# A change to a kernel

A Trainium2 kernel in Tile. Each change is traced through the code before it is run; then its result is given, and at the end why.

## The inputs

From the reference program:

~~~python
D_MODEL = 1024
BATCH = 1
SEQ = 1024
DEPTH = 1
GRID_W = 64
N_HEADS = 8
HEAD_DIM = 64
ATTN_WIDTH = N_HEADS * HEAD_DIM
CONV_WIDTH = D_MODEL // 2
CONV_K = 3
WIN_ROWS_MAX = 8
WIN_COLS = 16
Q_COL_BLOCK = 16
KEY_COL_SPAN = 32
D_FF = 4 * D_MODEL
EPS = 1e-6
NEG_INF = -1e30
PROJ_SPLITS = [ATTN_WIDTH, ATTN_WIDTH, ATTN_WIDTH, CONV_WIDTH, CONV_WIDTH, CONV_WIDTH, D_MODEL]
PROJ_WIDTH = 3 * ATTN_WIDTH + 3 * CONV_WIDTH + 2 * D_MODEL
kernel_name = "hybrid_natten2d_shortconv_gated_encoder"
_drawn_inputs = setup_inputs
def setup_inputs(seed: int = 0) -> dict:
    key = jax.random.key(seed)
    ks = jax.random.split(key, 16)
    f32 = jnp.float32
    def nrm(k, shape, scale):
        return jax.random.normal(k, shape, f32) * scale
    return {
        "x": nrm(ks[0], (BATCH, SEQ, D_MODEL), 1.0),
        "norm1_g": 1.0 + nrm(ks[1], (DEPTH, D_MODEL), 0.02),
        "w_in": nrm(ks[2], (DEPTH, D_MODEL, PROJ_WIDTH), D_MODEL ** -0.5),
        "q_norm_g": 1.0 + nrm(ks[3], (DEPTH, HEAD_DIM), 0.02),
        "k_norm_g": 1.0 + nrm(ks[4], (DEPTH, HEAD_DIM), 0.02),
        "rpb": nrm(ks[5], (DEPTH, N_HEADS, 2 * WIN_ROWS_MAX - 1, 2 * WIN_COLS - 1), 0.5),
        "conv_w": nrm(ks[6], (DEPTH, CONV_K, CONV_WIDTH), CONV_K ** -0.5),
        "w_attn_branch": nrm(ks[7], (DEPTH, ATTN_WIDTH, D_MODEL), ATTN_WIDTH ** -0.5),
        "w_conv_branch": nrm(ks[8], (DEPTH, CONV_WIDTH, D_MODEL), CONV_WIDTH ** -0.5),
        "w_o": nrm(ks[9], (DEPTH, D_MODEL, D_MODEL), D_MODEL ** -0.5),
        "norm2_g": 1.0 + nrm(ks[10], (DEPTH, D_MODEL), 0.02),
        "w_mlp_in": nrm(ks[11], (DEPTH, D_MODEL, D_FF), D_MODEL ** -0.5),
        "w_mlp_out": nrm(ks[12], (DEPTH, D_FF, D_MODEL), D_FF ** -0.5),
    }
def setup_inputs(seed=0):
    import zlib
    import numpy as np
    out = dict(_drawn_inputs(seed))
    spreads = {}
    factors = {'norm1_g': 2.842, 'q_norm_g': 22.906, 'k_norm_g': 28.354, 'norm2_g': 12.19, 'rpb': 34.065}
    for name, (base, spread) in spreads.items():
        noise = np.random.default_rng([zlib.crc32(name.encode()), seed]).standard_normal(out[name].shape)
        drawn = base * np.exp(spread * noise) if base else spread * noise
        out[name] = __import__('jax').numpy.asarray(drawn.astype(out[name].dtype))
    for name, factor in factors.items():
        out[name] = (out[name] * factor).astype(out[name].dtype)
    return out
~~~

## The kernel

This version passes the check below. Parts that the changes do not touch are left out, as marked.

~~~python
from contextlib import ExitStack
from itertools import islice
import numpy as np
import concourse.bass as bass
import concourse.tile as tile
from concourse import mybir
from concourse._compat import with_exitstack
F32 = mybir.dt.float32
F16 = mybir.dt.float16
BF16 = mybir.dt.bfloat16
I32 = mybir.dt.int32
AF = mybir.ActivationFunctionType
OP = mybir.AluOpType
AX = mybir.AxisListType.X
D = 1024
S = 1024
H = 8
HD = 64
FF = 4096
EPS = 1e-6
NEG = -1e30
EXP = 0x7F800000
def plan():
    def block(w, groups, per=2, tiles=8, first=0):
        return [(w, first + k, per, groups) for k in range(0, tiles, per)]
# ... lines 26 to 41 left out
def encoder_block(ctx: ExitStack, tc: tile.TileContext, x, weights, cols, gqk, rel, masks, out):
    nc = tc.nc
    V, A, G, T, SP = nc.vector, nc.scalar, nc.gpsimd, nc.tensor, nc.sync
    base = ctx.enter_context(tc.tile_pool(name="base", bufs=1))
    rawp = ctx.enter_context(tc.tile_pool(name="rawp", bufs=5))
    wsp = ctx.enter_context(tc.tile_pool(name="wsp", bufs=2))
    dram = ctx.enter_context(tc.tile_pool(name="dram", bufs=1, space=bass.MemoryType.DRAM))
    psum = ctx.enter_context(tc.tile_pool(name="psum", bufs=2, space=bass.MemoryType.PSUM))
    ctx.enter_context(tc.manual_schedule())
    banks = {"d": 3, "s": 3, "o": 2}
    def bank(tag):
        return psum.tile([128, 512], F32, name="ps_" + tag, tag=tag, bufs=banks[tag])
    def bank16(tag):
        return psum.tile([128, 1024], F16, name="ps16_" + tag, tag=tag, bufs=banks[tag])
    rc = [0]
    def anybank():
        rc[0] += 1
        return bank("dsodsods"[rc[0] % 8])
    sc = base.tile([128, 512], F32, name="sc")
    sci = sc.bitcast(I32)
    area = {"keep": [0, 0, 144], "prep": [144, 144, 240], "tmp": [240, 240, 512]}
    def cols_of(kind, n):
        a = area[kind]
        if a[1] + n > a[2]:
            assert kind != "keep"
            a[1] = a[0]
        a[1] += n
        return slice(a[1] - n, a[1])
    def keep(n=1):
        return cols_of("keep", n)
    def tmp(n=1):
        return cols_of("tmp", n)
    def at(c, i, n=1):
        return slice(c.start + i, c.start + i + n)
    def mul(a, b, out=None):
        out = out or tmp(a.stop - a.start)
        V.tensor_tensor(sc[:, out], sc[:, a], sc[:, b], op=OP.mult)
        return out
    def pow2(mx, top, s, inv, floor=True, more=0):
        if floor:
            V.tensor_scalar(sc[:, mx], sc[:, mx], 1e-30, None, op0=OP.max)
            yield
        V.tensor_scalar(sci[:, inv], sci[:, mx], EXP, None, op0=OP.bitwise_and)
        yield
        V.tensor_scalar(sci[:, s], sci[:, inv], -1.0, float((254 + top) << 23), op0=OP.mult, op1=OP.add)
        V.tensor_scalar(sci[:, inv], sci[:, inv], 1.0, float(-(top + more) * (1 << 23)), op0=OP.mult, op1=OP.add)
        yield
    fg, bg = [], []
    WAIT = "w"
    def advance(g):
        try:
            return next(g) or True
        except StopIteration:
            return False
    def step(n=1):
        for _ in range(n):
            for g in list(fg):
                if not advance(g):
                    fg.remove(g)
    def tick(n=1):
        for _ in range(n):
            i = 0
            while i < len(bg):
                r = advance(bg[i])
                if not r:
                    bg.pop(i)
                elif r == WAIT and side[0]:
                    i += 1
                else:
                    break
    def drain():
        while fg:
            step()
    def flush():
        forced[0] = True
        while bg:
            tick()
            step()
        forced[0] = False
    late, units, forced, side = [], [0], [False], [False]
    work = [0]
    def apart(mark, n=3, of=units):
        while of[0] < mark + n and not forced[0]:
            yield WAIT
    def built(*chs):
        forced[0] = True
        while not all(ch.split for ch in chs):
            tick()
            step()
        forced[0] = False
    ones, turn = base.tile([128, 132], BF16, name="ones"), [0]
    V.memset(ones, 1.0)
    def ones_col():
        turn[0] = (turn[0] + 1) % 4
        return ones[:, 128 + turn[0]:129 + turn[0]]
    def all_sum(a, out, bk, floor, lag=1):
        T.matmul(bk[:, 0:1], ones[:, 0:128], a, start=True, stop=True)
        yield
        yield from apart(units[0], lag)
        V.tensor_scalar(sc[:, out], bk[:, 0:1], floor, None, op0=OP.max)
        yield
# ... lines 143 to 155 left out
    def settle():
        while late:
            late.pop(0)()
    wpool = {"ws": wsp}
    loads, loaded, done, vhome = [], [0], [0], []
    def load_into(t, ch, p):
        m = ch.widths[p][0] * ch.widths[p][1]
        SP.dma_start(t, bass.AP(tensor=weights.tensor, offset=weights.offset + ch.offs[p], ap=[[m, 128], [1, m]]))
    def load_upto(n):
        while loaded[0] < min(n, len(loads)):
            ch, p = loads[loaded[0]]
            loaded[0] += 1
            t = rawp.tile([128, 1024], F32, name="raw")
            load_into(t[:, :ch.widths[p][0] * ch.widths[p][1]], ch, p)
            ch.raw.append(t)
    class Chunk:
        def __init__(self, kind, widths, tag, rows, half, more):
            self.kind, self.bank = kind, {"V": "o", "Q": "o", "K": "s", "C": "d"}.get(kind)
            self.tag, self.rows, self.widths, self.more = tag, rows, widths, more
            self.offs = []
            self.raw, self.ready, self.half, self.pool = [], more > 0, half, () if half is None else (1,)
            self.split = False
        def prep(self):
# ... lines 179 to 183 left out
            if self.kind in "QKCG":
                self.parts = wsp.tile([128, 2, tot], F16, name="w16_ws", tag="ws")
# ... lines 186 to 194 left out
                yield from apart(units[0], 2 if self.kind == "Q" else 3)
                yield from all_sum(c, b, bank(self.bank) if self.bank else anybank(), 1e-36)
                yield from pow2_half(b, 14, s, self.inv, more=self.more)
            else:
# ... lines 199 to 204 left out
            if self.half is not None:
                if not self.half:
                    vhome.append(wsp.tile([128, 2, 2, tot], F16, name="w16_v", tag="ws"))
                self.parts = vhome[0][:, self.half]
            elif self.kind not in "QKCG":
                self.parts = wpool[self.tag].tile([128, 2, tot], F16, name="w16_" + self.tag, tag=self.tag)
# ... lines 211 to 217 left out
            for it in todo + [None]:
# ... lines 219 to 229 left out
                if it:
                    p, parts, f = it
                    if p in self.pool:
                        scaled[p] = w1p.tile([128, 1024], F32, name="scaled", bufs=1)
# ... lines 234 to 242 left out
        def largest(self, rm, a, b):
# ... lines 244 to 258 left out
            if self.kind != "V":
                yield from apart(units[0], 3 if self.kind != "O" else 1 + (self is cO[1]))
            yield from all_sum(c, b, bank(self.bank) if self.bank else anybank(), 1e-30, self.kind != "V")
    def push(*chunks):
        for ch in chunks:
            bg.append(ch.prep())
# ... lines 265 to 269 left out
    for (kind, j), pieces in plan():
# ... lines 271 to 274 left out
        for p, (k, w) in enumerate(ch.widths):
            ch.offs.append(offset)
            if kind != "X" and (kind, j) != ("1", 0):
                loads.append((ch, p))
            offset += 128 * k * w
# ... lines 280 to 283 left out
    cQ, cK = chunks["Q", 0], chunks["K", 0]
    cG.bank = cA[0].bank = cB[0].bank = "d"
    pqk, pln = ExitStack(), ExitStack()
    wqk = pqk.enter_context(tc.tile_pool(name="pqk", bufs=2, side="right"))
    w1p = pln.enter_context(tc.tile_pool(name="pln", bufs=2, side="right"))
    xt = base.tile([128, 8, D], F32, name="xt", tag="Q")
    u16 = base.tile([128, 4, 2, D], F16, name="u16", tag="K")
    def load_x(b):
        SP.dma_start(xt[:, b], x[b * 128:(b + 1) * 128, :])
    gq = wqk.tile([128, 2, HD], F32, name="gq", bufs=1)
# ... lines 294 to 308 left out
    idi = w1p.tile([128, 128], I32, name="idi", bufs=1)
    ident = w1p.tile([128, 128], F16, name="ident", bufs=1)
    G.iota(idi, pattern=[[1, 128]], base=0, channel_multiplier=-1)
    V.tensor_scalar(ident, idi, 0.0, None, op0=OP.is_equal)
    UT = base.tile([128, 2, 8, S], F16, name="uT", tag="U")
    VT = base.tile([128, 8, 2, 512], F16, name="vT", tag="V")
    def gain(g, top, s, inv):
        m = tmp()
        V.tensor_reduce(sc[:, m], g, axis=AX, op=OP.max, apply_absolute_value=True)
        yield
        V.tensor_scalar(sc[:, m], sc[:, m], 2.0 ** -20, None, op0=OP.max)
        yield
        yield from pow2(m, top, s, inv, floor=False)
# ... lines 322 to 335 left out
    def pow2_half(ss, top, s, inv, more=0):
        V.tensor_scalar(sci[:, ss], sci[:, ss], EXP, None, op0=OP.bitwise_and)
        yield
        V.tensor_scalar(sci[:, ss], sci[:, ss], 1.0, float(1 << 23), op0=OP.mult, op1=OP.add)
        yield
        V.tensor_scalar(sci[:, ss], sci[:, ss], 1, EXP, op0=OP.logical_shift_right, op1=OP.bitwise_and)
        yield
        V.tensor_scalar(sci[:, s], sci[:, ss], -1.0, float((190 + top) << 23), op0=OP.mult, op1=OP.add)
        V.tensor_scalar(sci[:, inv], sci[:, ss], 1.0, float((64 - top - more) << 23), op0=OP.mult, op1=OP.add)
        yield
    def norm(xin, sq, u, y):
        ss = tmp()
        A.activation(sq, xin, AF.Square, accum_out=sc[:, ss])
        yield
        yield from rstd(ss, D, y, 9)
        A.activation(u[:, 0], xin, AF.Copy, scale=sc[:, y])
        yield
        V.scalar_tensor_tensor(u[:, 1], xin, sc[:, y], u[:, 0], op0=OP.mult, op1=OP.subtract)
    def ln_trans(u16, b, dst):
        for s in range(2):
            pt = bank16("o")
            for k in range(8):
                T.transpose(pt[:, k * 128:(k + 1) * 128], u16[:, s, k * 128:(k + 1) * 128], ident)
            o = dst[:, s, :, b * 128:(b + 1) * 128]
            i = pt.rearrange("p (k t) -> p k t", k=8)
            if s == 0:
                A.activation(o, i, AF.Copy)
            else:
                V.tensor_copy(o, i)
    def ln_turn(u16, b, dst):
        SP.dma_start_transpose(dst[:, :, :, b * 128:(b + 1) * 128].rearrange("p s k t -> p (s k) t"),
                               u16.rearrange("p s k -> p (s k)"))
    PASSES = ((0, 0), (0, 1), (1, 0))
    def group(ps, pairs):
        return [(ps, l, r, i == 0, i == len(pairs) - 1) for i, (l, r) in enumerate(pairs)]
    def tok_mms(ps, act, b, ch, nk, w, c, n=512):
        return group(ps, [(act(sa, k)[:, b * 128:(b + 1) * 128], ch.parts[:, sw, k * w + c:k * w + c + n])
                          for k in range(nk) for sa, sw in PASSES])
    def ch_mms(ps, act, half, ch, nk, w, c):
        return group(ps, [(ch.parts[:, sw, k * w + c:k * w + c + 128], act(sa, k)[:, half * 512:half * 512 + 512])
                          for k in range(nk) for sw, sa in PASSES])
    actU = lambda s, k: UT[:, s, k]
    sgq, isgq = keep(), keep()
    sq = w1p.tile([128, D], F32, name="sq", bufs=1)
    ys = keep(8)
    ln = [norm(xt[:, b], sq, u16[:, b % 4], at(ys, b)) for b in range(8)]
    GS = dram.tile([128, 4, 4, 2, 512], F16, name="gs")
    turned, formed = [0], [0]
    SFORM = (6, 8, 10, 12)
    def sforms():
        for n, start in enumerate(SFORM):
# ... lines 387 to 392 left out
            f = wqk.tile([128, 4, 512], F32, name="sform", bufs=1)
            v = wqk.tile([128, 4, 2, 512], F16, name="s16", bufs=2)
# ... lines 395 to 402 left out
    def sform_store(n, v):
        yield from apart(units[0], 1)
        SP.dma_start(GS[:, n], v)
        formed[0] = n + 1
    def ln_step(b, n=1):
        for _ in range(n):
            advance(ln[b])
    def qk_gain():
        g = gq[:, 0]
        V.tensor_tensor(g, g, gq[:, 1], op=OP.mult)
        yield
        yield from gain(g, 11, sgq, isgq)
    def v_unit(b, j, steps, ticks):
        ps = bank("ds"[b % 2])
        n, c = (512, 0) if j is None else (256, 256 * j)
        def post():
            hi, lo = (VT[:, b, s, c:c + n] for s in range(2))
            A.activation(hi, ps[:, :n], AF.Copy, scale=2.0 ** -20)
            V.scalar_tensor_tensor(lo, ps[:, :n], 2.0 ** -20, hi, op0=OP.mult, op1=OP.subtract)
        w = vhome[0] if j is None else vhome[0][:, j]
        unit(group(ps[:, :n], [(UT[:, sa, k, b * 128:(b + 1) * 128], w[..., sw, k * 256:(k + 1) * 256])
                               for k in range(8) for sa, sw in PASSES]), post, steps, ticks)
# ... lines 425 to 454 left out
    for p in range(11):
# ... lines 456 to 462 left out
        for q in (p,) if p < 6 else (2 * p - 6, 2 * p - 5):
            c = q // 2 + 3
            if c < 8 and q % 2 == 0:
                ln_step(c, 2)
                ln_turn(u16[:, c % 4], c, UT)
# ... lines 468 to 472 left out
    def bias_load(p):
        t = wbias.tile([128, 2, 3, 128], F32, name="bias")
        SP.dma_start(t.rearrange("p e b k -> p (e b k)"), rel[p])
        m = wbias.tile([128, 2, 384], F32, name="biasm")
        return t, m
    def bias_make(t, m, e):
        te = t[:, e].rearrange("p b k -> p (b k)")
        V.scalar_tensor_tensor(te, te, sc[:, cinv], mk[:, 0], op0=OP.mult, op1=OP.add)
        G.tensor_tensor(m[:, e], te, mk[:, 1], op=OP.add)
    def qk_vec(ps, inv, kind, res):
        qs = wqk.tile([128, 512], F32, name="qs", bufs=3)
        sq = wqk.tile([128, 512], F32, name="sq", bufs=1)
# ... lines 485 to 500 left out
        t = wqk.tile([128, 8, 2, r, HD], F16, name=kind + "16", tag="q16")
# ... lines 502 to 508 left out
    def finish_qk(n):
        kind, b = todo[n]
        while not q16[n]:
            step()
        dst = QD.rearrange("p a e w t -> p (a e w) t") if kind == "q" else KD
        SP.dma_start_transpose(dst[:, :, b * 128:(b + 1) * 128], q16.pop(n)[0].rearrange("p h w r d -> p (h w r d)"))
    for n, (kind, b) in enumerate(todo):
        ch = cQ if kind == "q" else cK
        if b == 0:
            push(cK if kind == "q" else cConv[0])
        ps = bank("do"[n % 2])
        q16[n] = []
        def post(ps=ps, kind=kind, n=n, ch=ch):
            fg.append(qk_vec(ps, ch.inv, kind, q16[n]))
        unit(tok_mms(ps, actU, b, ch, 8, 512, 0), post, 4, 3)
        if n == 3:
            forced[0] = True
            while formed[0] < 4:
                step()
            forced[0] = False
            QD = base.tile([128, 4, 2, 2, S], F16, name="qD", tag="Q")
            KD = base.tile([128, 8, S], F16, name="kD", tag="K")
            pln.close()
            base2 = ctx.enter_context(tc.tile_pool(name="base2", bufs=1))
            BT = base2.tile([128, 2, 4, S], F16, name="bT", tag="B")
            pbias = ExitStack()
            wbias = pbias.enter_context(tc.tile_pool(name="pbias", bufs=2))
            mk = wbias.tile([128, 2, 384], BF16, name="mk", bufs=1)
            SP.dma_start(mk, masks)
            cneg, cinv = keep(), keep()
            V.tensor_scalar(sc[:, cneg], sc[:, isgq], -(2.0 ** -15), None, op0=OP.mult)
            V.tensor_scalar(sc[:, cinv], sc[:, sgq], 2.0 ** 15, None, op0=OP.mult)
            bias = {0: bias_load(0)}
        if n >= 3:
            finish_qk(n - 3)
        if n in (5, 6):
            bias_make(*bias[0], n - 5)
        if b == 7:
            flush()
    settle()
    conv_ready = {}
    def conv_start(j):
        ch = cConv[j]
        ch.cwj = cols_of("prep", 3)
        V.tensor_scalar(sc[:, ch.cwj], sc[:, at(consts, 8 + 3 * j, 3)], sc[:, ch.inv], None, op0=OP.mult)
    conv_start(0)
    push(cConv[1])
    first = [bank("o"), bank("o")]
    for half in range(2):
        unit(ch_mms(first[half], actU, half, cConv[0], 8, 384, 0), None, 8, 4)
        finish_qk(13 + half)
    while not q16[15]:
        step()
    settle()
    finish_qk(15)
    settle()
    drain()
    pqk.close()
    p2 = ExitStack()
    w2p = p2.enter_context(tc.tile_pool(name="p2", bufs=2))
    def perm(t, half=None):
        v = t.rearrange("p (r b c) -> p b r c", r=16, b=8)
        return v if half is None else v[:, 4 * half:4 * half + 4]
    def conv_post(j, g, half, ps, d):
        ch = cConv[j]
        p3 = ps.rearrange("p (b r c) -> p b r c", b=4, r=16)
        if g == 0:
            if half == 0:
                d["z"] = w2p.tile([128, S + 2], F32, name="z", bufs=1)
                G.memset(d["z"][:, 0:1], 0.0)
                G.memset(d["z"][:, S + 1:S + 2], 0.0)
            A.activation(perm(d["z"][:, 1:S + 1], half), p3, AF.Copy, scale=sc[:, ch.inv])
            return
        if g == 1:
            zn = perm(d["z"][:, 1:S + 1], half)
            V.tensor_tensor(zn, p3, zn, op=OP.mult)
            if half == 1:
                d["cv"] = w2p.tile([128, S], F32, name="cv", bufs=1)
                conv_tail.append(conv_taps(ch, d))
            return
        while not d.get("taps"):
            yield
        cv = d["cv"]
        V.tensor_tensor(perm(cv, half), p3, perm(cv, half), op=OP.mult)
        if half == 1:
            conv_tail.append(conv_split(j, cv))
    def conv_taps(ch, d):
        z, cv, c = d["z"], d["cv"], ch.cwj
        A.activation(cv, z[:, 0:S], AF.Copy, scale=sc[:, at(c, 0)])
        yield
        yield
        V.scalar_tensor_tensor(cv, z[:, 1:S + 1], sc[:, at(c, 1)], cv, op0=OP.mult, op1=OP.add)
        yield
        G.tensor_scalar(z[:, 2:], z[:, 2:], sc[:, at(c, 2)], 1.0, op0=OP.mult, op1=OP.mult)
        yield
        for c in range(0, S, 256):
            G.tensor_tensor(cv[:, c:c + 256], cv[:, c:c + 256], z[:, c + 2:c + 258], op=OP.add)
        yield
        d["taps"] = True
    def conv_split(j, cv):
        ch = cConv[j]
        m, s, inv = tmp(), tmp(), tmp()
        A.activation(BT[:, 1, j].bitcast(BF16), cv, AF.Square, accum_out=sc[:, m])
        yield
        V.tensor_scalar(sc[:, m], sc[:, m], 1e-36, None, op0=OP.max)
        yield
        yield from pow2_half(m, 14, s, inv)
        mul(inv, ch.inv, at(rowsB, j))
        G.tensor_scalar(cv, cv, sc[:, s], 1.0, op0=OP.mult, op1=OP.mult)
        yield
        bh, bl = (BT[:, w, j].rearrange("p (b r c) -> p b r c", b=8, r=16) for w in range(2))
        A.activation(bh, perm(cv), AF.Copy)
        yield
        pv = perm(cv)
        for b in range(0, 8, 2):
            G.tensor_tensor(bl[:, b:b + 2], pv[:, b:b + 2], bh[:, b:b + 2], op=OP.subtract)
    def conv_mms(first):
        for j in range(4):
            if j:
                flush()
                conv_start(j)
            if 0 < j < 3:
                push(cConv[j + 1])
            elif j == 3:
                side[0] = True
                push(cG, cA[0], cB[0])
            d = {}
            for g in range(3):
                for half in range(2):
                    if j == 0 and g == 0:
                        ps = first[half]
                    else:
                        ps = bank("d")
                        yield from ch_mms(ps, actU, half, cConv[j], 8, 384, 128 * g)
                    conv_q.append(conv_post(j, g, half, ps, d))
    conv_q, conv_live, conv_tail = [], [], []
    for k in range(4):
        V.tensor_scalar(sc[:, at(rowsA, k)], sc[:, cV[k // 2].inv], 2.0 ** 20, None, op0=OP.mult)
    for ch in cA:
        ch.ready = True
    def conv_step(n):
        conv_live.extend(conv_q)
        conv_q.clear()
        while conv_live and not advance(conv_live[0]):
            conv_live.pop(0)
        for _ in range(n):
            if conv_tail and not advance(conv_tail[0]):
                conv_tail.pop(0)
    steps = [(p, i, e) for p in range(4) for i in range(8) for e in range(2)]
    N = len(steps)
    st, obank = {}, {}
    def rng(i):
        lo, hi = max(i - 1, 0), min(i + 1, 7)
        return lo, hi - lo + 1
    def at_qk(s):
        p, i, e = steps[s]
        lo, nb = rng(i)
        ps = bank("s")
        for w in range(2):
            T.matmul(ps[:, :nb * 128], QD[:, p, e, w, i * 128:(i + 1) * 128],
                     KD[:, 2 * p + e, lo * 128:(lo + nb) * 128], start=w == 0, stop=w == 1)
        st[s] = {"ps": ps, "n": nb * 128}
    def at_max(s):
        p, i, e = steps[s]
        d = st[s]
        t, m = bias[p]
        if 0 < i < 7:
            bm = m[:, e]
        else:
            bm = (t[:, e, 1:3] if i == 0 else t[:, e, 0:2]).rearrange("p b k -> p (b k)")
        z = d["z"] = w2p.tile([128, 384], F32, name="sz", bufs=5)
        d["mx"] = tmp()
        V.tensor_tensor_reduce(z[:, :d["n"]], d["ps"][:, :d["n"]], bm, sc[:, cneg], 3.0e38, OP.add, OP.min,
                               accum_out=sc[:, d["mx"]])
    def at_exp(s):
        d = st[s]
        if s % 2 == 0:
            d["sums"] = tmp(2)
        d["sm"] = at(st[s - s % 2]["sums"], s % 2)
        z = d["z"][:, :d["n"]]
        A.activation(z, z, AF.Exp, scale=-1.0, bias=sc[:, d["mx"]], accum_out=sc[:, d["sm"]])
    def at_recip(s):
        r = tmp(2)
        V.reciprocal(sc[:, r], sc[:, st[s]["sums"]])
        V.tensor_scalar(sc[:, r], sc[:, r], 2.0 ** 14, None, op0=OP.mult)
        st[s]["r"], st[s + 1]["r"] = at(r, 0), at(r, 1)
    def at_hi(s):
        d = st[s]
        n, e = d["n"], s % 2
        P = d["P"] = w2p.tile([128, 1536], F16, name="P16", bufs=3) if e == 0 else st[s - 1]["P"]
        d["hi"], d["lo"] = (P[:, (2 * e + w) * n:(2 * e + w + 1) * n] for w in range(2))
        A.activation(d["hi"], d["z"][:, :n], AF.Copy, scale=sc[:, d["r"]])
    def at_lo(s):
        d = st[s]
        V.scalar_tensor_tensor(d["lo"], d["z"][:, :d["n"]], sc[:, d["r"]], d["hi"], op0=OP.mult, op1=OP.subtract)
    def at_turn(s):
        d = st[s]
        PT = d["PT"] = w2p.tile([128, 12, 128], F16, name="PT", bufs=4)
        SP.dma_start_transpose(PT[:, :4 * d["n"] // 128], d["P"][:, :4 * d["n"]])
    def at_pv(s):
        p, i, _ = steps[s]
        lo, nb = rng(i)
        if i % 4 == 0:
            obank[p] = bank("o")
        O = obank[p]
        seq = [(k, sp, sv) for k in range(nb) for sp, sv in PASSES]
        for n, (k, sp, sv) in enumerate(seq):
            for e in range(2):
                hd = (2 * p + e) * HD
                T.matmul(O[64 * e:64 * e + 64, (i % 4) * 128:(i % 4 + 1) * 128],
                         VT[:, lo + k, sv, hd:hd + HD], st[s]["PT"][:, (2 * e + sp) * nb + k],
                         start=n == 0, stop=n == len(seq) - 1)
        for e in range(2):
            del st[s + e]
    def at_out(s):
        p, i, _ = steps[s]
        if i % 4 == 3:
            O = obank[p]
            half = slice((i // 4) * 512, (i // 4 + 1) * 512)
            hi, lo_ = QD[:, p, 0, 0, half], QD[:, p, 0, 1, half]
            A.activation(hi, O, AF.Copy, scale=2.0 ** -14)
            V.scalar_tensor_tensor(lo_, O, 2.0 ** -14, hi, op0=OP.mult, op1=OP.subtract)
    conv = conv_mms(first)
    def emit(n):
        for ps, l, r, a, b in islice(conv, n):
            T.matmul(ps, l, r, start=a, stop=b)
    for k in range(N + 13):
        p, w = k // 16, k % 16
        if p < 3 and w == 3:
            bias[p + 1] = bias_load(p + 1)
        if p < 3 and w in (9, 11):
            bias_make(*bias[p + 1], (w - 9) // 2)
        ok = lambda d: 0 <= k - d < N
        if ok(0):
            at_qk(k)
        emit(4)
        if ok(1):
            at_max(k - 1)
        if ok(4):
            at_hi(k - 4)
        if k % 2 and ok(3):
            at_recip(k - 3)
        if ok(5):
            at_lo(k - 5)
        if k % 2 == 0 and ok(6):
            at_turn(k - 6)
        if ok(1):
            at_exp(k - 1)
        units[0] += 1
        conv_step(1)
        tick(1)
        emit(4 if k % 8 == 0 else 3)
        if k % 2 == 1 and ok(11):
            at_pv(k - 11)
        if k % 2 == 0 and ok(12):
            at_out(k - 12)
    emit(1000)
    while conv_live or conv_tail or conv_q:
        conv_step(1)
    for ch in cB:
        ch.ready = True
    built(cG)
    p2.close()
    pbias.close()
    p3 = ExitStack()
    wpool["wa"] = wpool["wb"] = p3.enter_context(tc.tile_pool(name="wab", bufs=2))
    w3p = p3.enter_context(tc.tile_pool(name="p3", bufs=2))
    M = (base.tile([128, 8, S], F16, name="mH", tag="K"), base.tile([128, 8, S], F16, name="mL", tag="V"))
    actA = lambda s, k: QD[:, k, 0, s]
    actB = lambda s, k: BT[:, s, k]
    s4T = w3p.tile([128, 2, 4, 512], F16, name="s4T", bufs=1)
    free = lambda o: (lambda s: QD[:, o + s, 1].rearrange("p w t -> p (w t)").rearrange("p (k t) -> p k t", k=4))
    FORM = [lambda s: UT[:, s, 0:4, 0:512], lambda s: UT[:, s, 4:8, 0:512], lambda s: UT[:, s, 0:4, 512:1024],
            lambda s: UT[:, s, 4:8, 512:1024], free(0), free(2), lambda s: s4T[:, s]]
    actS = lambda f, s, k: FORM[f](s)[:, k]
    def turn_s(i, f):
        for n in range(4):
            for s in range(2):
                SP.dma_start_transpose(FORM[f](s)[:, :, 128 * n:128 * n + 128], GS[:, n, i, s])
    for i, f in ((1, 4), (2, 5), (3, 6)):
        turn_s(i, f)
    def sum_of(sm):
        b, a = cols_of("prep", 1), ones_col()
        V.tensor_reduce(sc[:, b], sc[:, sm], axis=AX, op=OP.add)
        V.tensor_copy(a, sc[:, b])
        return a, work[0]
    def scale_of(am, more, n=3):
        a, mark = am
        yield from apart(mark, n * 6144, work)
        b, s, inv = cols_of("prep", 1), cols_of("prep", 1), keep()
        yield from all_sum(a, b, anybank(), 1e-36)
        yield from pow2_half(b, 14, s, inv, more)
        return s, inv
    def rows_scaled(ch, g):
        for i in range(2):
            while len(ch.raw) <= i:
                yield WAIT
            for k in range(4):
                v = ch.raw[i].rearrange("p (n k c) -> p k n c", n=2, k=4)[:, k]
                A.activation(v, v, AF.Copy, scale=sc[:, at(g, 4 * i + k)])
            yield
    def forms_sum(ch, t, gap):
        sm = cols_of("prep", 2)
        for i in range(2):
            while len(ch.raw) <= i:
                yield WAIT
            A.activation(t[:, 2:4].rearrange("p a c -> p (a c)"), ch.raw[i], AF.Square, accum_out=sc[:, at(sm, i)])
            yield
        ch.r = [ch.raw[i].rearrange("p (n m) -> p n m", n=2) for i in range(2)]
        (w11, w12), (w21, w22) = ([r[:, 0], r[:, 1]] for r in ch.r)
        for o, a, b in ((0, w11, w12), (1, w12, w22), (2, t[:, 0], w22), (3, t[:, 2], w21)):
            G.tensor_tensor(t[:, o], a, b, op=OP.add)
        yield from apart(work[0], gap * 6144, work)
        ch.sum = sum_of(sm)
        yield
    def parts(todo, s, then):
        prev = None
        for n, it in enumerate(todo + [None]):
            if prev:
                o, w = prev
                V.scalar_tensor_tensor(o(1), w, sc[:, s], o(0), op0=OP.mult, op1=OP.subtract)
                then(n - 1)
            if it:
                o, w = it
                A.activation(o(0), w, AF.Copy, scale=sc[:, s])
            prev = it
            yield
    def forms_split(ch, t, s, P):
        def then(n):
            if n == 1 and ch is not c1[0]:
                done[0] += 2
                load_upto(done[0] + 5)
        r = ch.r
        todo = [(0, 1, r[0][:, 0:1]), (1, 3, r[1]), (3, 5, t[:, 0:2]), (5, 7, t[:, 2:4])]
        yield from parts([((lambda i, a=a, b=b: P[:, a:b, i]), w) for a, b, w in todo], s, then)
    def prep_s(n):
        ch = cS[n]
        t = w3p.tile([128, 4, 512], F32, name="gsum", bufs=1)
        yield from rows_scaled(ch, g1)
        yield from forms_sum(ch, t, 2)
        s, ch.inv = yield from scale_of(ch.sum, 9, 2)
        while done[0] < ch.first:
            yield WAIT
        ch.P = wsp.tile([128, 7, 2, 512], F16, name="w16_s", tag="ws")
        yield from forms_split(ch, t, s, ch.P)
        ch.split = True
    SEVEN = {1: (0, 0), 6: (4, 5), 5: (2, 3), 4: (3, 6), 2: (1, 1), 7: (5, 4), 3: (6, 2)}
    def seven(P, act, c0, c1, posts, steps, ticks, order=(1, 6, 5, 4, 2, 7, 3)):
        ps = {}
        at_w = P if callable(P) else lambda w, i, k: P[:, w, i, k * 128:k * 128 + 128]
        for i in order:
            f, w = SEVEN[i]
            ps[i] = anybank()[:, c0:c1]
            post = posts.get(i)
            unit(group(ps[i], [(at_w(w, sw, k), act(f, sa, k)[:, c0:c1])
                               for k in range(4) for sw, sa in PASSES]),
                 post and (lambda post=post: post(ps)), steps, ticks)
    def m_split(n, m, s):
        A.activation(M[0][:, n], m, AF.Copy, scale=sc[:, s])
        yield
        V.scalar_tensor_tensor(M[1][:, n], m, sc[:, s], M[0][:, n], op0=OP.mult, op1=OP.subtract)
    def m_done(n, m):
        mx, s = tmp(), tmp()
        V.tensor_reduce(sc[:, mx], m, axis=AX, op=OP.max, apply_absolute_value=True)
        yield
        yield from pow2(mx, 14, s, at(rowsM, n))
        yield from m_split(n, m, s)
    def gate_units(n, tail=None):
        sg = w3p.tile([128, 4, 512], F32, name="sg")
        z = [sg[:, i] for i in range(4)]
        if n == 0:
            for g in range(2):
                for half in range(2):
                    ps = anybank()
                    unit(ch_mms(ps, actU, half, cG, 8, 256, 128 * g),
                         lambda ps=ps, g=g, half=half: A.activation(z[2 * half + g], ps, AF.Sigmoid,
                                                                    scale=sc[:, cG.inv]), 3, 4)
            return sg
        def post7(ps):
            V.tensor_tensor(z[2], ps[7], z[1], op=OP.add)
            V.tensor_tensor(z[1], ps[5], z[1], op=OP.subtract)
            V.tensor_tensor(z[3], ps[5], z[2], op=OP.subtract)
            V.tensor_tensor(z[2], ps[4], z[2], op=OP.add)
            if tail:
                A.activation(sg[:, 2:], sg[:, 2:], AF.Sigmoid, scale=sc[:, cS[n].inv])
                tail(sg, 1)
        def post3(ps):
            V.tensor_tensor(z[1], ps[3], z[1], op=OP.add)
            c = 2 if tail else 4
            A.activation(sg[:, :c], sg[:, :c], AF.Sigmoid, scale=sc[:, cS[n].inv])
            if tail:
                tail(sg, 0)
        seven(cS[n].P, actS, 0, 512, {
            1: lambda ps: A.activation(z[0], ps[1], AF.Copy),
            6: lambda ps: V.tensor_tensor(z[1], ps[6], z[0], op=OP.add),
            2: lambda ps: V.tensor_tensor(z[0], ps[2], z[0], op=OP.add),
            7: post7, 3: post3}, 2, 4 if n < 7 else 6, (1, 6, 2, 4, 5, 7, 3))
        return sg
    def branch_units(n, post):
        j, cc = n // 2, (n % 2) * 128
        for g, act, ch in ((0, actA, cA[j]), (1, actB, cB[j])):
            built(ch)
            for half in range(2):
                ps = anybank()
                unit(ch_mms(ps, act, half, ch, 4, 256, cc),
                     lambda ps=ps, g=g, half=half, ch=ch: post(g, half, ps, sc[:, ch.inv]), 2, 4)
    for n in range(8):
        built(cG if n == 0 else cS[n])
        if n < 7:
            bg.append(prep_s(n + 1))
        m = w3p.tile([128, 2, 512], F32, name="m", bufs=1)
        mf = m.rearrange("p a t -> p (a t)")
        if n < 7:
            sg = gate_units(n)
            if n in (1, 3, 5):
                push(cA[n // 2 + 1], cB[n // 2 + 1])
            if n == 0:
                turn_s(0, 2)
            def post(g, half, ps, iv, sg=sg, m=m):
                t = sg[:, 2 * half + g]
                V.scalar_tensor_tensor(t, ps, iv, t, op0=OP.mult, op1=OP.mult)
                if g == 1:
                    V.tensor_tensor(m[:, half], sg[:, 2 * half], t, op=OP.add)
            branch_units(n, post)
            late.append(lambda n=n, mf=mf: fg.append(m_done(n, mf)))
        else:
            push(cO[0])
            tick(4)
            y = w3p.tile([128, 4, 512], F32, name="gsum", bufs=1)
            branch_units(n, lambda g, half, ps, iv: A.activation(y[:, 2 * half + g], ps, AF.Copy, scale=iv))
            settle()
            drain()
            s7 = tmp()
            def bound():
                mm, m2, mx = tmp(4), tmp(2), tmp()
                V.tensor_reduce(sc[:, mm], y, axis=AX, op=OP.max, apply_absolute_value=True)
                yield
                V.tensor_tensor(sc[:, m2], sc[:, mm.start:mm.start + 4:2], sc[:, mm.start + 1:mm.start + 4:2],
                                op=OP.add)
                V.tensor_reduce(sc[:, mx], sc[:, m2], axis=AX, op=OP.max)
                yield from pow2(mx, 14, s7, at(rowsM, 7))
                for ch in cO:
                    ch.ready = True
            fg.append(bound())
            def last(sg, half):
                o = slice(2 * half, 2 * half + 2)
                V.tensor_tensor(sg[:, o], sg[:, o], y[:, o], op=OP.mult)
                V.tensor_tensor(m[:, half], sg[:, 2 * half], sg[:, 2 * half + 1], op=OP.add)
                t = slice(512 * half, 512 * half + 512)
                A.activation(M[0][:, 7, t], m[:, half], AF.Copy, scale=sc[:, s7])
                V.scalar_tensor_tensor(M[1][:, 7, t], m[:, half], sc[:, s7], M[0][:, 7, t],
                                       op0=OP.mult, op1=OP.subtract)
            gate_units(7, last)
            u2T = base.tile([128, 4, 2, 4, 512], F16, name="u2T", tag="U")
            c1[0].raw = [u2T[:, 3, i].rearrange("p k t -> p (k t)").bitcast(F32) for i in range(2)]
            for i in range(2):
                load_into(c1[0].raw[i], c1[0], i)
            X1 = base.tile([128, 8, D], F32, name="x1", tag="Q")
# ... lines 967 to 974 left out
    w4p = p4.enter_context(tc.tile_pool(name="p4", bufs=2))
    U2 = (u2T,
          w4p.tile([128, 3, 2, 4, 512], F16, name="u2x", bufs=1))
    HS = [dram.tile([128, 7, 4, 512], F32, name=f"hs{s}") for s in range(4)]
    actM = lambda s, k: M[s][:, k]
    actU2 = lambda f, s, k: U2[f // 4][:, f % 4, s, k]
    def sums(f, sub):
        z = [f[:, i] for i in range(7)]
        for o, a, b, op in ((5, 0, 2, OP.subtract), (2, 2, 3, OP.subtract), (4, 2, 0, OP.subtract), (6, 1, 4, OP.add)):
            sub.tensor_tensor(z[o], z[a], z[b], op=op)
            yield
    pair_done, fv, halves, last_done = [0], [], {}, []
    def squares(n, ss, blocks=(0, 1), c=slice(0, D)):
        a = (c.stop - c.start) // 128
        for i in blocks:
            A.activation(SQJ[:, :a], X1[:, n + 4 * i, c].rearrange("p (a t) -> p a t", a=a), AF.Square,
                         accum_out=sc[:, at(ss, i)])
        yield
    def last_block(i):
# ... lines 994 to 998 left out
        if i == 0:
            fv.append((base.tile([128, 7, 512], F32, name="form", tag="V"),
                       wsp.tile([128, 7, 2, 512], F16, name="v16", tag="ws")))
# ... lines 1002 to 1005 left out
    def pair(n):
# ... lines 1007 to 1011 left out
        else:
# ... lines 1013 to 1017 left out
            if not n:
                fv.append((w4p.tile([128, 7, 512], F32, name="form", tag="as"),
                           w4p.tile([128, 7, 2, 512], F16, name="v16", tag="as")))
# ... lines 1021 to 1038 left out
    TAGS = ((base2, "B"), (base, "K"), (base, "V"))
    tsum = {}
    def gate(i):
        while pe_done[0] < i - 2 or (i == 2 and pair_done[0] < 4):
            yield
    def need(i):
        while i not in ready:
            assert bg
            forced[0] = True
            tick()
            step()
        forced[0] = False
    P1 = {}
    def sums1(q):
        ch = c1[q]
        if q == 0:
            tsum[0] = U2[1][:, 2].rearrange("p s k t -> p (s k t)").bitcast(F32).rearrange("p (i c) -> p i c", i=4)
        elif q % 2 == 0:
            while q == 2 and pair_done[0] < 4:
                yield
            t = wsp.tile([128, 2, 4, 512], F32, name="tsum", tag="ws")
            for i in range(2):
                tsum[q + i] = t[:, i]
        yield from rows_scaled(ch, g2)
        yield from forms_sum(ch, tsum[q], 3 if q else 0)
    def prep1(q):
        ch = c1[q]
        s, ch.inv = yield from scale_of(ch.sum, 9, 1)
        yield from gate(q)
        pool, tag = TAGS[q % 3]
        P = P1[q] = pool.tile([128, 7, 2, 512], F16, name="w16_1", tag=tag)
        yield from forms_split(ch, tsum[q], s, P)
        ready.add(q)
        if 1 < q < 15:
            yield from sums1(q + 1)
    SQJ = U2[1][:, 0, :, :, 384:512].rearrange("p s k t -> p (s k) t").bitcast(BF16)
    m_free = [False]
    def prep_m():
# ... lines 1077 to 1089 left out
        last = w4p.tile([128, 2, 512], F16, name="t4", bufs=1)
        def place(f, n=1):
            if f == 6:
                return lambda i: last[:, i].rearrange("p (k c) -> p k c", k=4)
            k, c = 4 * (f // 3), 128 * (f % 3)
            return lambda i: M[0][:, k:k + 4, 512 * i + c:512 * i + c + 128]
        def form(w):
            return w.rearrange("p (k c) -> p k c", k=4)
        def then(n):
            if n < 4:
                o, a, b = ((w11, w11, w12), (w12, w12, w22), (w22, w22, w11), (w21, w21, w22))[n]
                V.tensor_tensor(o, a, b, op=OP.add)
# ... lines 1102 to 1110 left out
    def proj(b, half, post=None, mms=None):
        ps = anybank()
        def fin():
            o = X1[:, b, 512 * half:512 * half + 512]
            V.scalar_tensor_tensor(o, ps, sc[:, cO[half].inv], o, op0=OP.mult, op1=OP.add)
            if post:
                post()
        mm = tok_mms(ps, actM, b, cO[half], 8, 512, 0)
        if mms is None:
            unit(mm, fin, 6, 8 if half else 4)
        else:
            mms.append((mm, fin))
    def wait(n):
        for _ in range(n):
            yield
    def first1():
        yield from sums1(0)
        yield from prep1(0)
# ... lines 1129 to 1172 left out
    def quad(q, c0=0, c1=512):
        need(q)
        if c0 == 0:
# ... lines 1176 to 1178 left out
            AS[q] = w4p.tile([128, 7, 512], F32, name="as", tag="as")
        ps = {}
        z = [AS[q][:, i, c0:c1] for i in range(7)]
        def post6(ps):
            V.tensor_tensor(z[5], ps[6], z[4], op=OP.add)
            if c0:
                post5(ps)
        def post5(ps):
            V.tensor_tensor(z[1], ps[5], z[5], op=OP.subtract)
        def post7(ps):
            V.tensor_tensor(z[6], ps[7], z[5], op=OP.add)
            V.tensor_tensor(z[2], ps[4], z[6], op=OP.add)
            V.tensor_tensor(z[3], ps[5], z[6], op=OP.subtract)
        def post3(ps):
            V.tensor_tensor(z[1], ps[3], z[1], op=OP.add)
            if c1 == 512:
                fg.append(h_done(q))
# ... lines 1196 to 1200 left out
    def whole(q):
        quad(q)
        pe_done[0] = q + 1
# ... lines 1204 to 1217 left out
    def w2x_load(s):
        pool = later["pool"] if s == 1 else wsp
        X2[s] = pool.tile([128, 4, 1024], F32, name="w2x", tag="w2x" if s == 1 else "ws", bufs=1 if s == 1 else 2)
        for i in range(4):
            load_into(X2[s][:, i], c2x[s], i)
    def h_load(n):
        s, f = n // 7, ORDER[n % 7][0]
        later["h", n] = later["hf"][:, n % 4]
        SP.dma_start(later["h", n], HS[s][:, f])
    ORDER = ((0, "w11"), (4, "t2"), (1, "w21"), (5, "t3"), (2, "t1"), (3, "t4"), (6, "w22"))
    def prep2(s):
# ... lines 1229 to 1235 left out
        if s == 0:
            yield from gate(16)
            OPS[16] = TAGS[16 % 3][0].tile([128, 2, 2, 2048], F16, name="ops", tag=TAGS[16 % 3][1])
# ... lines 1239 to 1254 left out
        if s == 0:
            yield from gate(17)
            P = OPS[17] = TAGS[17 % 3][0].tile([128, 2, 2, 2048], F16, name="ops", tag=TAGS[17 % 3][1])
# ... lines 1258 to 1264 left out
        for o, (f, name) in enumerate(ORDER):
# ... lines 1266 to 1269 left out
            if n > 1:
                OPS[i] = pool.tile([128, 2, 2, 2048], F16, name="ops", tag=tag)
            P = OPS[i]
# ... lines 1273 to 1308 left out
    def first2():
        h0 = wsp.tile([128, 2, 4, 512], F32, name="h0", tag="ws")
        w2x_load(0)
        later["h", 0] = h0[:, 0]
        SP.dma_start(h0[:, 0], HS[0][:, 0])
        later["t2"] = lambda: h0[:, 1].rearrange("p (a k) t -> p a (k t)", a=2)
        yield from wait(12)
# ... lines 1316 to 1319 left out
    later["hf"] = base.tile([128, 4, 4, 512], F32, name="hf", tag="U")
# ... lines 1321 to 1327 left out
    w5p = later["pool"] = p5.enter_context(tc.tile_pool(name="p5", bufs=1, reuse_waits="tile"))
    acc = {i: w5p.tile([128, 4, 512], F32, name=f"acc{i}") for i in (1, 6, 7)}
    t2 = w5p.tile([128, 2, 1024], F32, name="t2")
    later["t2"] = lambda: t2
    later["junk"] = w5p.tile([128, 2048], BF16, name="junk")
    combined = set()
    PLACE = {2: ((0, 0),), 4: ((4, 512), (0, 512)), 5: ((4, 0),), 6: ((0, 512),)}
    SUM = {0: 1, 1: 6, 3: 7}
# ... lines 1336 to 1351 left out
    for n in range(28):
        s, o = n // 7, n % 7
        need(16 + n)
        P = OPS.pop(16 + n)
        inv = c2[s].inv
        for j in range(4):
            bk = anybank()
            for c, m in ((0, 256), (256, 256)) if n == 27 and j == 3 else ((0, 512),):
                ps = bk[:, c:c + m]
                def post(ps=ps, j=j, o=o, s=s, c=c, m=m, inv=inv):
# ... lines 1362 to 1370 left out
                    before = {2: 0, 4: 3, 5: 3, 6: 1}[o]
                    while s == 3 and (j, before) not in combined:
                        step()
                    for b, d in PLACE[o]:
# ... lines 1375 to 1399 left out
def kernel(x, norm1_g, w_in, q_norm_g, k_norm_g, rpb, conv_w, w_attn_branch, w_conv_branch, w_o,
# ... lines 1401 to 1428 left out
    args = {k[3:]: nc.dram_tensor(k, v.shape, mybir.dt.from_np(v.dtype), kind="ExternalInput").ap()
            for k, v in arrays.items()}
    args["out"] = nc.dram_tensor("out_y", (S, D), F32, kind="ExternalOutput").ap()
# ... lines 1432 to 1437 left out
~~~

## The check

Each version is built for the chip and then run in the instruction-level simulator with its race detector on. The run must end, and the outputs must be finite and agree with the reference within bounds. A version can fail by a data race, a semaphore race, a deadlock, NaN or inf, wrong values, a read of memory that it has not written, or a refusal by the build. The simulator fills memory that was never written with NaN and refuses most reads of bytes that still belong to an earlier tile. Tile gives a tile its slot at its first write; tiles of one tag take their slots in the order in which the code first writes them, while other ready work may be reordered; a deadlock over slots is found when the kernel is built.

## Change 1, to the kernel above

~~~diff
--- before.py
+++ after.py
@@ -709,8 +709,8 @@
         p, i, _ = steps[s]
         lo, nb = rng(i)
         if i % 4 == 0:
-            obank[p] = bank("o")
-        O = obank[p]
+            obank[p, i // 4] = bank("o")
+        O = obank[p, i // 4]
         seq = [(k, sp, sv) for k in range(nb) for sp, sv in PASSES]
         for n, (k, sp, sv) in enumerate(seq):
             for e in range(2):
@@ -723,7 +723,7 @@
     def at_out(s):
         p, i, _ = steps[s]
         if i % 4 == 3:
-            O = obank[p]
+            O = obank[p, i // 4]
             half = slice((i // 4) * 512, (i // 4 + 1) * 512)
             hi, lo_ = QD[:, p, 0, 0, half], QD[:, p, 0, 1, half]
             A.activation(hi, O, AF.Copy, scale=2.0 ** -14)
@@ -732,7 +732,7 @@
     def emit(n):
         for ps, l, r, a, b in islice(conv, n):
             T.matmul(ps, l, r, start=a, stop=b)
-    for k in range(N + 13):
+    for k in range(N + 15):
         p, w = k // 16, k % 16
         if p < 3 and w == 3:
             bias[p + 1] = bias_load(p + 1)
@@ -760,8 +760,8 @@
         emit(4 if k % 8 == 0 else 3)
         if k % 2 == 1 and ok(11):
             at_pv(k - 11)
-        if k % 2 == 0 and ok(12):
-            at_out(k - 12)
+        if k % 2 == 0 and ok(14):
+            at_out(k - 14)
     emit(1000)
     while conv_live or conv_tail or conv_q:
         conv_step(1)
~~~

### Trace

1. The hunks in order.
   - `at_pv`: the dictionary key of the output bank changes from `p` to `(p, i // 4)`, at the write and at the read. PSUM tag "o", 2 bufs.
   - `at_out`: reads `obank[p, i // 4]`.
   - The loop bound grows from `N + 13` to `N + 15`, which adds k = 77 and 78 (N = 64).
   - `at_out` is called with lag 14 in place of 12, still on even k.

2. Index mapping. `steps` runs over p in 0..3, i in 0..7, e in 0..1, so s = 16p + 2i + e. `at_pv(k - 11)` with odd k gives even s (e = 0), and `at_out(k - 14)` with even k also gives even s. The bank is allocated at i % 4 == 0, so at s = 0, 8, 16, ..., 56, which is k = 11, 19, 27, ..., 67. It is closed by i % 4 == 3, s = 6, 14, ..., 62: `at_pv` at k = 17, 25, ..., 73. The old `at_out` ran at k = 18, 26, ..., 74; the new one runs at k = 20, 28, ..., 76.

3. Is the key right after the delay? At k = 19, `at_pv(8)` has p = 0, i = 4 and writes `obank[0, 1]`. At k = 20, `at_out(6)` has p = 0, i = 3 and reads `obank[0, 0]`. With the old key that read would have found the second bank; the new key separates them. At k = 28, `at_out(14)` (p = 0, i = 7) reads `obank[0, 1]`, while k = 27 created `obank[1, 0]`. The last read, k = 76, s = 62, p = 3, i = 7, reads `obank[3, 1]`, set at k = 67.

4. Slots of tag "o" in the loop. Bank X0 is first written at k = 11 and read in code at k = 20; X1 is written from k = 19; X2 from k = 27. X2 takes X0's slot, whose readers were emitted at k = 20. X3 at k = 35 takes X1's slot, read at k = 28. Two banks are live only at k = 19 to 20, with bufs 2.

5. Who else takes "o" in the loop? `first = [bank("o"), bank("o")]` are written before the loop and read by `conv_post` for g = 0. Those two are queued in `conv_q` when `conv_mms` finishes its first halves. For j = 0, g = 0 nothing is yielded, so the first `emit(4)` at k = 0 appends both, and `conv_step(1)` at k = 0 and k = 1 reads them. Both are free long before k = 11.

6. Prepared chunks may also take "o": `self.bank` is "o" only for V and Q kinds, and cConv is kind C, bank "d"; cG, cA[0], cB[0] are set to "d". Chunks pushed inside `conv_mms` are cConv[2], cConv[3], cG, cA[0] and cB[0], so none uses `anybank()` in this loop. An "o" tile inserted between X0's write and its late read, which would need a third slot, is therefore not found. The left-out tail of `prep` could matter, but the printed bank choice settles the allocation.

7. Does a wait cycle arise at k = 19? X1's first matmul, `at_pv(8)`, needs the slot of the bank before X0. For X1 that is one of the `first` banks, already read. X2's first matmul at k = 27 waits on X0's A and V reads, emitted at k = 20. Those reads depend on `at_pv(6)`'s matmuls, earlier on the tensor queue. Every edge points backward in code order.

8. Does the delayed write into QD collide? `at_out` writes `QD[:, p, 0, 0, half]` and `QD[:, p, 0, 1, half]`, e = 0 of pair p. `at_qk` of that pair reads all of `QD[:, p, e, w, i*128...]`; the reads for half 0 (i up to 3) end at s = 7, k = 7, before k = 20. For half 1 they end at k = 15, before k = 28. Later pairs use another p. The readers of the output, `actA`, run in `branch_units` after the loop, and k = 76 is inside range(79).

9. What do the two extra trips do? At k = 77, 78: p = 4, so `bias_load` and `bias_make` are skipped by `p < 3`. `ok(0)` to `ok(12)` fail, and `ok(14)` at 78 gives 64 < 64, false. `emit` draws from `conv`, consumed by `islice` or empty; `conv_step`, `tick` and `units[0] += 1` advance twice more. That may bring forward prep of cG, cA[0], cB[0]. `apart` compares marks relative to `units`, so it only releases sooner, and `built(cG)` forces the rest anyway.

10. Could the faster prep take a buffer early? `p2` and `pbias` close only after `built(cG)`. The tag "ws" tile for cG is written in the push order; `cB.ready` is set after the loop, and `cA.ready` before it. `load_upto` order follows the same generators, and Tile makes the slot waits.

11. Scratch columns. `at_out` uses none, and `tmp` holds 272 columns. Two further ticks rotate a few at most; `mx` and `r` are consumed within five trips. `st[s]` is deleted in `at_pv`, and `at_out` reads only `steps` and `obank`, so the delay finds no missing key.

12. PSUM conflict: X0 read at k = 20 by A and V while X1 accumulates on another bank. A then V share X0, and Tile serializes same-bank access of two engines. Accumulation groups of X1 are in a different bank, so no has_written bits of X0 are cleared.

13. Weighing. The riskiest access is the read of X0 after X1 has been allocated; `O = obank[p, i // 4]` and bufs 2 for "o" close it, with X2 not written until k = 27. No fault follows; the forecast is a pass, with some doubt for the left-out prep lines.

Verdict before the run: it passes the check (chance of passing: 93 in 100).

### Result

The version passed the check. It also gave the right result on a Trainium2 chip.

## Why change 1 passed

A near version read memory that it had not written, or went out of bounds:

~~~text
RuntimeError: Attempt to read data for psum tensor ps_o_2038 (id: 69) accessed memory that's potentially conflicting with
  - ps_o_1463 (line 53, id: 40)
~~~

From that version to this one:

~~~diff
--- before.py
+++ after.py
@@ -710,6 +710,6 @@
         lo, nb = rng(i)
         if i % 4 == 0:
-            obank[p] = bank("o")
-        O = obank[p]
+            obank[p, i // 4] = bank("o")
+        O = obank[p, i // 4]
         seq = [(k, sp, sv) for k in range(nb) for sp, sv in PASSES]
         for n, (k, sp, sv) in enumerate(seq):
@@ -724,5 +724,5 @@
         p, i, _ = steps[s]
         if i % 4 == 3:
-            O = obank[p]
+            O = obank[p, i // 4]
             half = slice((i // 4) * 512, (i // 4 + 1) * 512)
             hi, lo_ = QD[:, p, 0, 0, half], QD[:, p, 0, 1, half]
~~~

The delayed output step is the place that could break. With lag 14, `at_out(6)` runs at k = 20, one trip after `at_pv(8)` at k = 19 has taken a new bank for p = 0. `at_out` reads all 512 columns of `O`, so it must get the bank that s = 0 to 6 filled. The key `obank[p, i // 4]` gives it that bank: (0, 0) at k = 20, while (0, 1) is being filled.

The near version differs only in the key. There `O = obank[p]` at k = 20 returns the second bank, in which only columns 0 to 127 (i = 4) have been written. The other 384 columns still belong to the slot's earlier tile. The message names this kind of pair: `ps_o_2038` is read while its bytes conflict with `ps_o_1463`. That these are the k = 19 bank and the tile before it in the slot is likely, since the message does not tie ids to trips. The rule comes from the message and the check's description.

The slots suffice as well. The next "o" bank is first written at k = 27 and takes the slot whose readers the code issued at k = 20. In the kernel before the change, lag 12 put the read at k = 18, before k = 19, and this protected the plain `obank[p]` key.

The trace in hindsight. Step 3 decided it: it paired the k = 20 read with the k = 19 allocation, which the near run bears out.

Step 4 is false in "Two banks are live only at k=19 to 20": the overlap recurs every eight trips, at k = 27 to 28 and on to k = 67 to 68. Two slots still suffice.

Step 5 is false in "`conv_step(1)` at k = 0 and k = 1 reads them": a g = 0 `conv_post` returns without yielding, so the `while` loop finishes both at k = 0.

Steps 6, 9 and 10 rested partly on left-out lines of `prep`. The result settles their doubt about the two extra trips for this version in the simulator, and the chip run also gave the right result.

To carry over. When a consumer's lag in a software pipeline grows past the next allocation stored under the same dictionary key, check that the key still names the tile the consumer wants, and that the tag's slots cover the longer life.
